# A change to a kernel

A Trainium2 kernel in raw Bass. Each change is traced through the code before it is run; then its result is given, and at the end why.

## The inputs

From the reference program:

~~~python
D_MODEL = 1024
BATCH = 1
SEQ = 256
DEPTH = 1
DIFF_HEADS = D_MODEL // 256
DIFF_QK_DIM = 64
DIFF_V_DIM = 2 * DIFF_QK_DIM
DIFF_WIDTH = DIFF_HEADS * DIFF_V_DIM
MOBA_HEADS = D_MODEL // 128
MOBA_HEAD_DIM = 64
MOBA_WIDTH = MOBA_HEADS * MOBA_HEAD_DIM
MOBA_BLOCK = 256
MOBA_TOPK = 3
MIX_WIDTH = DIFF_WIDTH + MOBA_WIDTH
Q_BLOCK = 128
DIFF_QK_COLS = DIFF_HEADS * 2 * DIFF_QK_DIM
IN_COLS = 2 * DIFF_QK_COLS + DIFF_WIDTH + 3 * MOBA_WIDTH
REL_BUCKETS = 32
REL_MAX_DIST = 128
N_BIAS_COLS = 2 * DIFF_HEADS + MOBA_HEADS
PEER_HEADS = 8
PEER_NKEYS = 128
PEER_N_EXPERTS = PEER_NKEYS * PEER_NKEYS
PEER_KEY_DIM = 128
PEER_TOPK = 16
PEER_CHUNK = 128
NORM_EPS = 1e-6
NEG_INF = -1e30
kernel_name = 'hymba_diffattn_moba_peer_block'
_drawn_inputs = setup_inputs
def setup_inputs(seed: int = 0) -> dict:
    key = jax.random.key(seed)
    ks = jax.random.split(key, 18)
    D = D_MODEL
    f32 = jnp.float32
    nrm = lambda k, shape, s: jax.random.normal(k, shape, f32) * s
    return {
        'x': nrm(ks[0], (BATCH, SEQ, D), 1.0),
        'c': nrm(ks[1], (BATCH, D), 1.0),
        'rel_bias': nrm(ks[2], (REL_BUCKETS, N_BIAS_COLS), 0.5),
        'w_ada': nrm(ks[3], (DEPTH, D, 6 * D), D ** -0.5),
        'b_ada': nrm(ks[4], (DEPTH, 6 * D), 0.02),
        'norm1_g': 1.0 + nrm(ks[5], (DEPTH, D), 0.05),
        'w_in': nrm(ks[6], (DEPTH, D, IN_COLS), D ** -0.5),
        'diff_lambda': nrm(ks[7], (DEPTH, 4, DIFF_QK_DIM), 0.1),
        'diff_subln_g': 1.0 + nrm(ks[8], (DEPTH, DIFF_V_DIM), 0.05),
        'w_out': nrm(ks[9], (DEPTH, MIX_WIDTH, D), MIX_WIDTH ** -0.5),
        'norm2_g': 1.0 + nrm(ks[10], (DEPTH, D), 0.05),
        'peer_wq': nrm(ks[11], (DEPTH, D, PEER_HEADS * 2 * PEER_KEY_DIM), D ** -0.5),
        'peer_keys': nrm(ks[12], (DEPTH, PEER_HEADS, 2, PEER_NKEYS, PEER_KEY_DIM), PEER_KEY_DIM ** -0.5),
        'peer_u': nrm(ks[13], (DEPTH, PEER_N_EXPERTS, D), D ** -0.5),
        'peer_v': nrm(ks[14], (DEPTH, PEER_N_EXPERTS, D), PEER_HEADS ** -0.5),
        'final_g': 1.0 + nrm(ks[15], (D,), 0.05),
    }
def setup_inputs(seed=0):
    import zlib
    import numpy as np
    out = dict(_drawn_inputs(seed))
    spreads = {}
    factors = {}
    for name, (base, spread) in spreads.items():
        noise = np.random.default_rng([zlib.crc32(name.encode()), seed]).standard_normal(out[name].shape)
        drawn = base * np.exp(spread * noise) if base else spread * noise
        out[name] = __import__('jax').numpy.asarray(drawn.astype(out[name].dtype))
    for name, factor in factors.items():
        out[name] = (out[name] * factor).astype(out[name].dtype)
    return out
~~~

## The kernel

This version passes the check below. Parts that the changes do not touch are left out, as marked.

~~~python
from contextlib import ExitStack
import concourse.bass as bass
from concourse import mybir
P = 128
D = 1024
SEQ = 256
DC = D // P
TT = SEQ // P
DIFF_HEADS = 4
MOBA_HEADS = 8
DH = 64
GW = 256
MAPS = 2 * DIFF_HEADS + MOBA_HEADS
# ... lines 14 to 16 left out
HEADS = 8
TOPK = 16
HK = HEADS * TOPK
KEYS = 128
LISTS = 2 * HEADS
BLOCKS = 128
STREAM = 2 * BLOCKS
# ... lines 24 to 30 stand in the diff
TURN_AT = 46
GATE_AT = 52
GT = 4
PT = 2
# ... lines 35 to 38 left out
EPS = 1e-6
MASKED = -1e30
LAMBDA_INIT = 0.8 - 0.6
QK_SCALE = DH ** -0.5
TABLE = P - 1 + SEQ
LOG_BUCKETS = [16, 19, 21, 24, 27, 31, 35, 40, 46, 52, 59, 67, 77, 87, 99, 113]
PIECE = DC * D
# ... lines 46 to 56 left out
def hybrid_peer_layer(nc, x, c_col, c_row, rel_t, w_mod, w_gate, cols, b_row, lam, final_g,
                      w_in, w_out, wq, keys_t, u_t, v_b, out):
    base = (nc.sbuf_base + 31) // 32 * 32
    with ExitStack() as ctx:
        ctx.enter_context(nc.sbuf_tensor("arena", [P, 52900], F32))
        def at(name, word, shape, dt=F32):
            return nc.alloc_sbuf_tensor_at(name, shape, dt, offset=base + 4 * word)
        def sem(name):
            return ctx.enter_context(nc.semaphore(name))
        R = [0, PIECE, 2 * PIECE, 3 * PIECE, 4 * PIECE]
        RAW0, X0, M0, G20, S0 = 40960, 45056, 47104, 51200, 52224
        act = at("act", 0, [P, BLOCKS, SEQ])
        sc1_w = at("sc1_w", R[0], [P, DC, D])
        sh1_w = at("sh1_w", R[2], [P, DC, D])
        g1_w = at("g1_w", R[4], [P, DC, D])
# ... lines 72 to 80 stand in the diff
        logit = at("logit", R[1] + 4096, [P, 2, 2, SEQ])
        prob = at("prob", R[1] + 5120, [P, 2, 2, SEQ])
        probT = at("probT", R[1] + 6144, [P, 2, 4, P])
        g1b = at("g1b", R[1] + 7168, [P, D])
        qk = at("qk", R[3], [P, 2 * PAIRS, SEQ])
        nat = at("nat", R[3] + 4096, [P, TT, D])
        acc = at("acc", R[3] + 6144, [P, D])
        crow = at("crow", R[3] + 7168, [P, D])
# ... lines 89 to 106 left out
        h2r = at("h2r", R[4] + 4096, [P, 2, DC, SEQ], F32R)
# ... lines 108 to 112 left out
        lam_in = at("lam_in", RAW0, [P, 4 * DH])
# ... lines 114 to 117 left out
        hT = at("hT", RAW0 + 2048, [P, DC, SEQ])
        xs = at("xs", X0, [P, TT, D])
        bias = at("bias", M0, [P, MAPS, SEQ])
        diff_out = at("diff_out", M0, [P, TT, 512])
        head_junk = at("head_junk", M0 + 1024, [P, TT * DIFF_HEADS, P])
        keys = at("keys", M0 + 2048, [P, LISTS, KEYS])
# ... lines 124 to 137 left out
        def sm(name, shape):
            n = 1
            for s in shape[1:]:
                n *= s
            t = at(name, small[0], shape)
            small[0] += (n + 7) // 8 * 8
            return t
        ccol = sm("ccol", [P, DC])
        cact = sm("cact", [P, DC])
        small_cols = sm("small_cols", [P, 6 * DC + 1])
# ... lines 148 to 150 left out
        a1 = sm("a1", [P, 2, DC])
        a2 = sm("a2", [P, 2, DC])
        sq = sm("sq", [P, 3, TT])
        rstd = sm("rstd", [P, 3, TT])
        sq_cols = sm("sq_cols", [P, TT, D // GW])
        sub08 = sm("sub08", [P, 1])
# ... lines 157 to 163 stand in the diff
        rlam = sm("rlam", [P, TT * DIFF_HEADS])
        hsq = sm("hsq", [P, TT * DIFF_HEADS])
        hrs = sm("hrs", [P, TT * DIFF_HEADS])
        assert small[0] <= S0 + 676
# ... lines 168 to 180 stand in the diff
        bias_in = [sem(f"bias_in{n}") for n in range(2)]
        const_ready, ones_ready, pool_step = map(sem, ("const_ready", "ones_ready", "pool_step"))
        cact_ready, squared, rooted, diag_ready, lam_exp, lam_ready = map(
            sem, ("cact_ready", "squared", "rooted", "diag_ready", "lam_exp", "lam_ready"))
        v_step = sem("v_step")
        ada_step = sem("ada_step")
# ... lines 187 to 194 stand in the diff
        pT_ready, pT_out, pv_done, pv_out, head_sq, nat_ready = map(
            sem, ("pT_ready", "pT_out", "pv_done", "pv_out", "head_sq", "nat_ready"))
        mixT_ready, mix_high, mix_split, x1_ready = map(sem, ("mixT_ready", "mix_high", "mix_split", "x1_ready"))
        x2T_ready, h2T_even, h2T_odd, h2_high, h2_split = map(
            sem, ("x2T_ready", "h2T_even", "h2T_odd", "h2_high", "h2_split"))
        q_out, s_ready, s_out = map(sem, ("q_out", "s_ready", "s_out"))
        gate_max, gate_exp, chosen_ready, cT_ready, cT_out = map(
            sem, ("gate_max", "gate_exp", "chosen_ready", "cT_ready", "cT_out"))
        high_ready, pool_low, vector_low, block_used, act_out, late_act = map(
            sem, ("high_ready", "pool_low", "vector_low", "block_used", "act_out", "late_act"))
        second_ready, onehot_ready, gates_ready, gates_used, gates_out = map(
            sem, ("second_ready", "onehot_ready", "gates_ready", "gates_used", "gates_out"))
# ... lines 207 to 219 stand in the diff
        def done_at(a):
            return [g for g, e, third in steps_at(a) if (e, third) == (1, 2)]
        def early(g, a):
# ... lines 223 to 225 left out
        ADA = ["g1", "sc2", "sh2", "g2"]
        ada_w = {"g1": g1_w, "sc2": sc2_w, "sh2": sh2_w, "g2": g2_w}
        def unit(a):
            return a // 8, a // 2 % TT, a // 4 % 2 * 2 + a % 2
        def score_banks(a):
# ... lines 231 to 236 stand in the diff
            return (4, 5, 2, 3)[g % 4]
        def gated_before(n):
            return GT * min(max(n - GATE_AT, 0), NG)
        def g_bank(g):
# ... lines 241 to 248 stand in the diff
        def _(sp):
            def load(name, dst, src):
# ... lines 251 to 282 stand in the diff
            sp.wait_ge(acc_ready, 1)
            load("wo", full["wo"], w_out)
            sp.wait_ge(group_done, N_IN)
            load("sh2", sh2_w, w_mod[2])
            sp.wait_ge(acc_ready, 2)
            load("wq0", full["wq0"], wq[0])
            sp.wait_ge(logits_ready, UNITS)
            load("keys", keys, keys_t)
            sp.wait_ge(acc_ready, 3)
            load("wq1", full["wq1"], wq[1])
            sp.wait_ge(x1_ready, N_OUT)
            load("g2", g2_w, w_gate[1])
            sp.wait_ge(rows_ready, 3)
# ... lines 296 to 309 left out
        def _(pool):
            pool.dma_start(rel[:, :], rel_t).then_inc(rel_in, 16)
            nc.gpsimd.iota(iota[:, :], [[1, P]], base=0, channel_multiplier=0,
                           allow_small_or_imprecise_dtypes=True).then_inc(const_ready, 1)
            nc.gpsimd.memset(ident[:, :], 0.0).then_inc(pool_step, 1)
            pool.wait_ge(pool_step, 1)
            nc.gpsimd.affine_select(out=ident[:, :], in_=ident[:, :], compare_op=ALU.not_equal, fill=1.0,
                                    base=0, pattern=[[-1, P]], channel_multiplier=1).then_inc(const_ready, 1)
            nc.gpsimd.memset(table[:, 0:P - 1], MASKED).then_inc(table_built, 1)
            pool.wait_ge(rel_in, 16)
            half = REL_BUCKETS // 2
            nc.gpsimd.tensor_copy(table[:, P - 1:P - 1 + half], rel[:, 0:half]).then_inc(table_built, 1)
            for n, lo in enumerate(LOG_BUCKETS):
                hi = (LOG_BUCKETS + [SEQ])[n + 1]
                nc.gpsimd.tensor_copy(table[:, P - 1 + lo:P - 1 + hi],
                                      rel[:, half + n:half + n + 1].broadcast_to([MAPS, hi - lo])
# ... lines 326 to 339 stand in the diff
                                            high_slot(w)[:, :, e * P:(e + 1) * P].bitcast(F32), ALU.subtract
                                            ).then_inc(group_low, 1)
            for n in range(POOL_LOW):
                pool.wait_ge(high_ready, n + 1)
                nc.gpsimd.tensor_tensor(lo_t[n % RAW][:, :], raw[n % RAW][:, :], hi_t[:, n % HI, :].bitcast(F32),
# ... lines 345 to 369 stand in the diff
            def high_columns(dst, a, b, nth, place, src_ready, even, odd, done):
# ... lines 371 to 377 stand in the diff
                sc.wait_ge(odd, b + 1)
                nc.scalar.activation(dst[:, 0, c:c + 2, :], hT[:, c:c + 2, :], ACT.Copy).then_inc(done, 1)
# ... lines 380 to 386 stand in the diff
                        sc.wait_ge(table_out, 16)
                    nc.scalar.activation(v[:, :, n:n + GW], src.rearrange("p (t n) -> p t n", t=TT), ACT.Copy
                                         ).then_inc(proj_out, 1)
                else:
                    n += PAIRS if kind == "k" else 0
                    nc.scalar.activation(qk[:, n:n + 2, :].rearrange("p a s -> p (a s)"), src, ACT.Copy,
                                         scale=QK_SCALE if kind == "q" else 1.0).then_inc(proj_out, 1)
            def exps(a):
# ... lines 395 to 398 left out
                for m in range(2):
                    nc.scalar.activation(prob[:, a % 2, m, 0:nk], logit[:, a % 2, m, 0:nk], ACT.Exp,
                                         bias=nmax[:, a, m:m + 1], accum_out=psum_[:, a, m:m + 1]
                                         ).then_inc(exp_done, 1)
            def pT_copy(a):
                moba, t, _ = unit(a)
                n = (t + 1) * (1 + moba)
                sc.wait_ge(pT_ready, a + 1)
                if a >= 2:
# ... lines 408 to 422 stand in the diff
                    for g in (done_at(a - 1) if a else []):
                        if g + 2 < N_IN and not early(g, a - 1):
                            high_group(g + 2)
# ... lines 426 to 443 left out
            for b in (2, 3):
                sc.wait_ge(mixT_ready, 2 * b + 2)
                nc.scalar.activation(hh[:, 0, 2 * b:2 * b + 2, :], bank[b].rearrange("p (c s) -> p c s", c=2),
                                     ACT.Copy).then_inc(mix_high, 1)
            high_group(WO + 2)
            high_group(WO + 3)
            for g in range(N_OUT):
# ... lines 451 to 453 left out
                cols = slice(g * GW, (g + 1) * GW)
                for t in range(TT):
                    nc.scalar.activation(nat[:, t, cols], xs[:, t, cols], ACT.Square,
                                         accum_out=sq_cols[:, t, g:g + 1]).then_inc(squared, 1)
            sc.wait_ge(var_ready, 3)
# ... lines 459 to 465 stand in the diff
                                     ACT.Copy).then_inc(q_out, 1)
                if WQ + g + 2 < len(GROUPS):
                    high_group(WQ + g + 2)
            warm_table(0, ACT.Gelu)
            def high(n):
# ... lines 471 to 473 left out
                nc.scalar.activation(hi_t[:, n % HI, :], raw[n % RAW][:, :], ACT.Copy).then_inc(high_ready, 1)
# ... lines 475 to 528 left out
        def _(pe):
            def to_columns(src, done, chunks, place, scaled=False):
                for c in chunks:
                    for t in range(TT):
                        b, col = place(c)
                        dst, here = bank[b][:, col + t * P:col + (t + 1) * P], src[:, t, c * P:(c + 1) * P]
                        if scaled:
                            last = nc.tensor.matmul(dst, here, diag[:, t, :], start=True, stop=True)
                        else:
                            last = nc.tensor.transpose(dst, here, ident[:, :])
                    last.then_inc(done, 1)
            def mod_row(src, half, dst):
                return nc.tensor.matmul(dst, ones[:, :], src[:, half * 512:half * 512 + 512], start=True, stop=True)
            def group_step(w, x, dst, rows, e, third, x_split=None):
                name, col = GROUPS[w]
                high, low = high_slot(w), low_of[name]
                out = dst[:, e * 256:(e + 1) * 256]
# ... lines 546 to 552 stand in the diff
                        for part in range(2):
                            if rows:
                                nc.tensor.matmul(out, x[:, part, c, here], high[:, c, :],
                                                 start=(c == 0 and part == 0), stop=False)
                            else:
# ... lines 558 to 564 stand in the diff
                                                start=False, stop=(c == DC - 1))
                    else:
                        last = nc.tensor.matmul(out, low[:, c, col + e * P:col + (e + 1) * P], x[:, 0, c, :],
                                                start=False, stop=(c == DC - 1))
                if e == 1:
                    last.then_inc(group_done, 1)
            def group(w, x, dst, rows, x_split=None):
                for e in range(2):
# ... lines 573 to 583 stand in the diff
                moba, t, j = unit(a)
                j += DIFF_HEADS * moba
# ... lines 586 to 588 left out
                for m in range(2):
                    rows = slice(m * DH, (m + 1) * DH)
                    last = nc.tensor.matmul(bank[score_banks(a)[m]][:, 0:nk], qk[rows, j, t * P:(t + 1) * P],
                                            qk[rows, PAIRS + j, 0:nk], start=True, stop=True)
                last.then_inc(scores_ready, 1)
            def transposes(a):
                moba, t, _ = unit(a)
                if moba:
                    pe.wait_ge(exp_done, 2 * (a + 1))
                else:
# ... lines 599 to 604 stand in the diff
                    for kb in range(t + 1):
                        n = m * (t + 1) + kb
                        last = nc.tensor.transpose(bank[pT_bank(a)][:, n * P:(n + 1) * P],
                                                   prob[:, a % 2, m, kb * P:(kb + 1) * P], ident[:, :])
                last.then_inc(pT_ready, 1)
# ... lines 610 to 616 stand in the diff
                for m in range(1 + moba):
                    w, c0 = (DH, (2 * j + m) * DH) if moba else (P, j * P)
                    v0 = 512 * moba + c0
                    for kb in range(t + 1):
# ... lines 621 to 627 stand in the diff
                for step in steps_at(a) if a < LATE else []:
                    proj_step(*step)
                if a in (10, 11):
# ... lines 631 to 633 left out
                    mod_row(acc[:, :], a - 10, bank[5]).then_inc(rows_ready, 1)
                transposes(a)
                if a < LATE:
                    if a % 4 == 3:
                        pe.wait_ge(proj_out, 3 * (a // 4 + 1) + 2)
                    scores(a + 1)
                if a == LATE - 1:
                    pe.wait_ge(proj_out, N_IN)
# ... lines 642 to 647 left out
            to_columns(nat, mixT_ready, range(DC // 2), place_pairs)
            pe.wait_ge(nat_ready, 2 * TT)
# ... lines 650 to 656 stand in the diff
                if g >= 4:
                    pe.wait_ge(q_out, g - 3)
                group(WQ + g, h2r, bank[4 + g % 4], False, h2_split if g == 0 else None)
                if g == 5:
                    pe.wait_ge(acc_ready, 4)
                    for half in range(2):
                        last = mod_row(acc_g2, half, bank[half])
                    last.then_inc(rows_ready, 1)
            pe.wait_ge(loaded["keys"], 16)
            for g in range(TT * LISTS // 4):
# ... lines 667 to 671 left out
                for e in range(4):
                    l = 4 * four + e
                    last = nc.tensor.matmul(bank[s_bank(g)][:, e * P:(e + 1) * P], qT[:, l, t * P:(t + 1) * P],
# ... lines 675 to 751 left out
        def _(ve):
            steps = [0]
            ada_steps = [0]
            def link(ins):
                steps[0] += 1
                ins.then_inc(v_step, 1)
                ve.wait_ge(v_step, steps[0])
            def add_chunk(dst, w, c, done=None):
                if c == 0:
                    ins = nc.vector.tensor_scalar(dst[:, :], w[:, 0, :], cact[:, 0:1], None, ALU.mult)
                else:
                    ve.wait_ge(ada_step, ada_steps[0])
                    ins = nc.vector.scalar_tensor_tensor(out=dst[:, :], in0=w[:, c, :], scalar=cact[:, c:c + 1],
# ... lines 765 to 770 left out
            def mod_chunk(w, a, kind, col, c):
                return nc.vector.tensor_tensor_reduce(out=w[:, c, :], in0=w[:, c, :], in1=crow[:, :], scale=1.0,
                                                      scalar=bcol[:, col, c:c + 1], op0=ALU.mult, op1=ALU.add,
                                                      accum_out=a[:, kind, c:c + 1])
# ... lines 775 to 784 left out
            def root(n, nth, count):
                ve.wait_ge(squared, count)
                if n == 1:
                    link(nc.vector.tensor_reduce(sq[:, 1, :], sq_cols[:, :, :], AX.X, ALU.add))
                nc.vector.tensor_scalar(sq[:, n, :], sq[:, n, :], 1.0 / D, EPS, ALU.mult, ALU.add
                                        ).then_inc(var_ready, 1)
                ve.wait_ge(rooted, nth)
                link(nc.vector.reciprocal(rstd[:, n, :], rstd[:, n, :]))
                for t in range(TT):
                    nc.vector.tensor_scalar(diag[:, t, :], ident[:, :], rstd[:, n, t:t + 1], None, ALU.mult
                                            ).then_inc(diag_ready, 1)
            def modulate(a, n, c):
                nc.vector.scalar_tensor_tensor(out=a[:, 0, c], in0=a[:, 0, c], scalar=1.0, in1=gain[:, n, c],
                                               op0=ALU.add, op1=ALU.mult).then_inc(mod_ready, 1)
            def odd_chunk(a, b, nth, place, src_ready, odd):
# ... lines 800 to 806 stand in the diff
                two = slice(2 * b, 2 * b + 2)
                ve.wait_ge(high, b + 1)
# ... lines 809 to 855 stand in the diff
            nc.vector.tensor_scalar(sub08[:, :], sub, 1.0 - LAMBDA_INIT, None, ALU.mult)
            def logits(a):
# ... lines 858 to 866 left out
                nc.vector.tensor_tensor(logit[:, a % 2, :, 0:nk], banks[:, b0:b0 + 2, 0:nk],
                                        bias[:, m0:m0 + 2, 0:nk][:, :, ::-1], ALU.add).then_inc(logits_ready, 1)
# ... lines 869 to 871 left out
            def combine(a):
# ... lines 873 to 879 left out
                nc.vector.scalar_tensor_tensor(out=prob[:, a % 2, 0, 0:nk], in0=prob[:, a % 2, 0, 0:nk],
                                               scalar=rsum[:, a, 0:1], in1=prob[:, a % 2, 1, 0:nk],
                                               op0=ALU.mult, op1=ALU.add).then_inc(attn_ready, 1)
            def row_add(n, src, dst):
                ve.wait_ge(rows_ready, n)
# ... lines 885 to 891 stand in the diff
                    ada(k, range(c + n, c + n + 1))
            for a in range(8):
# ... lines 894 to 929 left out
            for b in range(DC // 2):
                src = bank[b].rearrange("p (c s) -> p c s", c=2)
# ... lines 932 to 943 left out
            for g in range(N_OUT):
                cols = slice(g * GW, (g + 1) * GW)
                ve.wait_ge(group_done, WO + g + 1)
                link(nc.vector.tensor_tensor(nat[:, :, cols], bank[4 + g].rearrange("p (t n) -> p t n", t=TT),
# ... lines 948 to 958 stand in the diff
            ada(3, range(DC))
            ve.wait_ge(g2row_in, 16)
            ve.wait_ge(rows_ready, 3)
            link(nc.vector.tensor_tensor(g2b[:, :], banks[:, 0:2, :].rearrange("p b n -> p (b n)"), g2b[:, :], ALU.add))
            nc.vector.tensor_scalar(g2b[:, :], g2b[:, :], 1.0 / GATE_SCALE, None, ALU.mult).then_inc(rows_read, 1)
            def top16(vals, idx, src, n):
                for k in range(0, TOPK, 8):
                    for l in range(n):
                        last = nc.vector.max(vals[:, l, k:k + 8], src(l))
                    link(last)
                    for l in range(n):
                        last = nc.vector.max_index(idx[:, l, k:k + 8], vals[:, l, k:k + 8], src(l))
                    link(last)
                    if k + 8 < TOPK:
                        for l in range(n):
                            last = nc.vector.match_replace(src(l), vals[:, l, k:k + 8], src(l), -3.0e38)
# ... lines 975 to 1074 left out
            for t in range(TT):
                ve.wait_ge(peer_ready, t + 1)
                link(nc.vector.tensor_tensor(peer[:, t, :], banks[:, 2 * t:2 * t + 2, :].rearrange("p b n -> p (b n)"),
                                             g2b[:, :], ALU.mult))
# ... lines 1079 to 1085 stand in the diff
                link(nc.vector.reciprocal(rstd[:, 2, t:t + 1], rstd[:, 2, t:t + 1]))
                nc.vector.scalar_tensor_tensor(out=xs[:, t, :], in0=xs[:, t, :], scalar=rstd[:, 2, t:t + 1],
                                               in1=final_gb[:, :], op0=ALU.mult, op1=ALU.mult
# ... lines 1089 to 1105 left out
    rows = {
        "x": np.asarray(x)[0],
        "c_col": column(np.asarray(c)[0]),
        "rel_t": np.ascontiguousarray(np.asarray(rel_bias)[:, maps].T),
        "c_row": np.ascontiguousarray(np.asarray(c).reshape(1, D)),
        "w_mod": np.ascontiguousarray(np.asarray(w_ada)[0].reshape(D, 6, DC, P).transpose(1, 3, 2, 0)[[0, 1, 3, 4]]),
# ... lines 1112 to 1131 left out
~~~

## The check

Each version is built for the chip and then run in the instruction-level simulator with its race detector on. The run must end, and the outputs must be finite and agree with the reference within bounds. A version can fail by a data race, a semaphore race, a deadlock, NaN or inf, wrong values, a read of memory that it has not written, or a refusal by the build. The simulator fills memory that was never written with NaN and refuses most reads of bytes that still belong to an earlier tile. The race detector takes semaphore waits and drains, with what follows from them, as order. Queue order serves between TensorE's matmuls and transposes, except in the row-tile case below; on another engine it does not order a compute instruction's write after an earlier compute instruction's read, whatever the distance. It also counts as data races, when nothing orders them, two engines on one PSUM bank and 32-partition quadrant, reads included; two matmuls from different row tiles of one tiling mode into one bank and quadrant; and two Pool instructions in which different Q7 cores both read or both write the same 16 partitions, the cores being counted from each operand's start partition. A wait on an engine's compute instruction covers its earlier compute instructions. Most reads of SBUF or PSUM bytes last written under another tensor's name are refused, padding included.

## Change 1, to the kernel above

~~~diff
--- before.py
+++ after.py
@@ -24,7 +24,7 @@
 RAW = 5
 HI = 3
 WS = 3
-PARTS = 4
+WHOLE = 6
 LATE = 13
 EXP_AT = 38
 POOL_LOW = 46
@@ -72,9 +72,10 @@
         sc2_w = at("sc2_w", R[0], [P, DC, D])
         sh2_w = at("sh2_w", R[2], [P, DC, D])
         g2_w = at("g2_w", R[1], [P, DC, D])
-        place = {"win0": R[4], "win1": R[0], "win2": R[2], "wo": R[4], "wq0": R[0], "wq1": R[2]}
-        full = {n: at(n, w, [P, DC, D]) for n, w in place.items()}
-        low_of = {n: at(n + "_low", w, [P, DC, D], F32R) for n, w in place.items()}
+        place = {"win0": R[4], "win1a": R[1] + 4096, "win1b": R[0], "win2": R[2], "wo": R[4], "wq0": R[0], "wq1": R[2]}
+        wide_of = {n: D // 2 if n in ("win1a", "win1b") else D for n in place}
+        full = {n: at(n, w, [P, DC, wide_of[n]]) for n, w in place.items()}
+        low_of = {n: at(n + "_low", w, [P, DC, wide_of[n]], F32R) for n, w in place.items()}
         high_of = [at("high0", R[3] + 4096, [P, DC, GW], F32R), at("high1", RAW0 + 2048, [P, DC, GW], F32R),
                    at("high2", R[3], [P, DC, GW], F32R), at("high3", R[3] + 2048, [P, DC, GW], F32R)]
         hh = at("hh", R[1], [P, 2, DC, SEQ], F32R)
@@ -157,7 +158,7 @@
         lsum = sm("lsum", [P, 2])
         lexp = sm("lexp", [P, 2])
         neglam = sm("neglam", [P, 1])
-        warm = sm("warm", [P, 2])
+        warm = sm("warm", [P, 3])
         nmax = sm("nmax", [P, UNITS, 2])
         psum_ = sm("psum_", [P, UNITS, 2])
         rsum = sm("rsum", [P, UNITS, 2])
@@ -168,13 +169,14 @@
         banks = ctx.enter_context(nc.psum_tensor("banks", [P, 8, 512], F32))
         bank = [banks[:, n, :] for n in range(8)]
         scratch = nc.dram_tensor("bias_table", [MAPS, TABLE], F32, kind="Internal")
-        x_in, c_in, small_in, lam_sem, rel_in, g1row_in, g2row_in, fin_in = map(
-            sem, ("x_in", "c_in", "small_in", "lam_sem", "rel_in", "g1row_in", "g2row_in", "fin_in"))
-        PIECES = [(0, 2), (2, 4), (4, 6), (6, 7), (7, 8)]
-        shift_in = [sem(f"shift_in{e}") for e in range(len(PIECES))]
-        scale_in = [sem(f"scale_in{e}") for e in range(len(PIECES))]
-        win_in = {n: [sem(f"{n}_in{g}") for g in range(D // GW)] for n in ("win0", "win1")}
-        names = ("win2", "g1", "sc2", "sh2", "wo", "wq0", "g2", "wq1", "keys")
+        c_in, small_in, lam_sem, rel_in, g1row_in, g2row_in, fin_in = map(
+            sem, ("c_in", "small_in", "lam_sem", "rel_in", "g1row_in", "g2row_in", "fin_in"))
+        x_in = [sem(f"x_in{t}") for t in range(TT)]
+        shift_in = [sem(f"shift_in{c}") for c in range(DC)]
+        scale_in = [sem(f"scale_in{c}") for c in range(DC)]
+        win0_in = [sem(f"win0_in{c}") for c in range(DC)]
+        win1a_in = [sem(f"win1a_in{c}") for c in range(DC)]
+        names = ("win1b", "win2", "g1", "sc2", "sh2", "wo", "wq0", "g2", "wq1", "keys")
         loaded = {n: sem(f"loaded_{n}") for n in names}
         raw_full = [sem(f"raw_full{n}") for n in range(RAW)]
         table_built, table_out, out_done = map(sem, ("table_built", "table_out", "out_done"))
@@ -187,8 +189,9 @@
         crow_in, crow_ready, sc1_ready, sh1_ready, mod_ready = map(
             sem, ("crow_in", "crow_ready", "sc1_ready", "sh1_ready", "mod_ready"))
         var_ready, acc_ready, rows_ready, rows_read = map(sem, ("var_ready", "acc_ready", "rows_ready", "rows_read"))
-        xT_ready, hT_even, hT_odd, h_high, h_split, proj_out = map(
-            sem, ("xT_ready", "hT_even", "hT_odd", "h_high", "h_split", "proj_out"))
+        rstd_ready, xn_ready = map(sem, ("rstd_ready", "xn_ready"))
+        xT_ready, hT_ready, h_high, h_split, proj_out = map(
+            sem, ("xT_ready", "hT_ready", "h_high", "h_split", "proj_out"))
         group_high, group_low, group_done = map(sem, ("group_high", "group_low", "group_done"))
         scores_ready, logits_ready, max_ready, exp_done, attn_ready = map(
             sem, ("scores_ready", "logits_ready", "max_ready", "exp_done", "attn_ready"))
@@ -207,13 +210,14 @@
         wh_ready, wl_ready, peer_ready, x2_ready, final_ready = map(
             sem, ("wh_ready", "wl_ready", "peer_ready", "x2_ready", "final_ready"))
         block = ctx.enter_context(nc.Block())
-        GROUPS = [(n, col) for n in ("win0", "win1", "win2", "wo", "wq0", "wq1") for col in range(0, D, GW)]
+        GROUPS = [(n, col) for n in ("win0", "win1a", "win1b", "win2", "wo", "wq0", "wq1")
+                  for col in range(0, wide_of[n], GW)]
         N_IN, N_OUT = 12, 4
         WO, WQ = N_IN, N_IN + N_OUT
         GIVES = [(kind, n * (GW if kind == "v" else 2)) for n in range(4) for kind in "qkv"]
-        STEPS = [(g, e, third) for g in range(N_IN) for e in range(2) for third in range(3)]
-        FIRST = 15
-        FILL = [5, 4, 5, 4, 5, 4, 4, 4, 5, 4, 4, 5, 4]
+        STEPS = [(g, e, third) for g in range(WHOLE, N_IN) for e in range(2) for third in range(3)]
+        FIRST = 3
+        FILL = [3, 2, 3, 2, 3, 2, 3, 3, 2, 3, 2, 3, 2]
         assert FIRST + sum(FILL) == len(STEPS) and len(FILL) == LATE
         def steps_at(a):
             return STEPS[FIRST + sum(FILL[:a]):FIRST + sum(FILL[:a + 1])]
@@ -231,6 +235,10 @@
             return (3, 4) if a > LATE and (a - LATE) % 2 else (0, 1)
         def pT_bank(a):
             return 5 if a > LATE and (a - LATE) % 2 else 2
+        def whole_bank(g):
+            return (0, 1, 2, 5, 6, 7)[g]
+        def x_place(c):
+            return 3 + c % 4 // 2, c % 2 * SEQ
         def same_banks(a):
             return a if a <= LATE else a - 1
         def s_bank(g):
@@ -241,8 +249,6 @@
             return (6, 7, 2, 3)[g % 4]
         def place_pairs(c):
             return c // 2, c % 2 * SEQ
-        def place_h(c):
-            return c // 4 * 2 + c % 2, c % 4 // 2 * SEQ
         def place_h2(c):
             return (c + 4) % 8, 0
         @block.sync
@@ -251,32 +257,40 @@
                 sp.dma_start(dst[:, :, :], src).then_inc(loaded[name], 16)
             sp.dma_start(crow[:, :], c_row.broadcast_to([P, D])).then_inc(crow_in, 16)
             sp.dma_start(ccol[:, :], c_col).then_inc(c_in, 16)
-            sp.dma_start(small_cols[:, :], cols).then_inc(small_in, 16)
-            sp.dma_start(lam_in[:, :], lam.broadcast_to([P, 4 * DH])).then_inc(lam_sem, 16)
-            sp.dma_start(xs[:, :, :], x.rearrange("(t p) d -> p t d", p=P)).then_inc(x_in, 16)
-            for e, (lo, hi) in enumerate(PIECES):
-                sp.dma_start(sh1_w[:, lo:hi, :], w_mod[0][:, lo:hi, :]).then_inc(shift_in[e], 16)
-                sp.dma_start(sc1_w[:, lo:hi, :], w_mod[1][:, lo:hi, :]).then_inc(scale_in[e], 16)
-            def load_groups(name, src):
-                for g in range(D // GW):
-                    c = slice(g * GW, (g + 1) * GW)
-                    sp.dma_start(full[name][:, :, c], src[:, :, c]).then_inc(win_in[name][g], 16)
+            for t in range(TT):
+                sp.dma_start(xs[:, t, :], x[t * P:(t + 1) * P, :]).then_inc(x_in[t], 16)
+            def load_mod(c):
+                sp.dma_start(sh1_w[:, c, :], w_mod[0][:, c, :]).then_inc(shift_in[c], 16)
+                sp.dma_start(sc1_w[:, c, :], w_mod[1][:, c, :]).then_inc(scale_in[c], 16)
+            def load_win(c):
+                sp.dma_start(full["win0"][:, c, :], w_in[0][:, c, :]).then_inc(win0_in[c], 16)
+                sp.dma_start(full["win1a"][:, c, :], w_in[1][:, c, 0:D // 2]).then_inc(win1a_in[c], 16)
             def load_bias(kind):
                 m = kind * UNITS // 2
                 sp.dma_start(bias[:, m:m + MAPS // 2, :],
                              bass.AP(tensor=scratch, offset=m * TABLE, ap=[[1, P], [TABLE, MAPS // 2], [1, SEQ]])
                              ).then_inc(bias_in[kind], 16)
-            load_groups("win0", w_in[0])
+            load_mod(0)
+            sp.dma_start(small_cols[:, :], cols).then_inc(small_in, 16)
+            load_win(0)
+            load_mod(1)
+            load_win(1)
+            sp.dma_start(lam_in[:, :], lam.broadcast_to([P, 4 * DH])).then_inc(lam_sem, 16)
+            load_mod(2)
+            for c in range(2, DC):
+                if c + 1 < DC:
+                    load_mod(c + 1)
+                load_win(c)
+            sp.wait_ge(sc1_ready, DC)
+            load("win1b", full["win1b"], w_in[1][:, :, D // 2:D])
             sp.wait_ge(table_out, 16)
             load_bias(0)
-            sp.wait_ge(sc1_ready, DC)
-            load_groups("win1", w_in[1])
             sp.wait_ge(sh1_ready, DC)
             load("win2", full["win2"], w_in[2])
             load_bias(1)
+            sp.wait_ge(group_done, WHOLE)
             sp.dma_start(g1b[:, :], b_row[0:1, :].broadcast_to([P, D])).then_inc(g1row_in, 16)
             sp.dma_start(g2b[:, :], b_row[1:2, :].broadcast_to([P, D])).then_inc(g2row_in, 16)
-            sp.wait_ge(group_done, 4)
             load("g1", g1_w, w_gate[0])
             sp.wait_ge(group_done, 8)
             load("sc2", sc2_w, w_mod[3])
@@ -326,14 +340,14 @@
                                       ).then_inc(table_built, 1)
             pool.wait_ge(table_built, 2 + len(LOG_BUCKETS))
             pool.dma_start(scratch.ap(), table[:, :]).then_inc(table_out, 16)
-            for w, (name, col) in enumerate(GROUPS):
+            for w, (name, col) in list(enumerate(GROUPS))[WHOLE:]:
                 if w == WO:
                     pool.wait_ge(pv_out, 1)
                     nc.gpsimd.tensor_tensor(head_junk[:, :, :].rearrange("p h d -> p (h d)"),
                                             diff_out[:, :, :].rearrange("p t d -> p (t d)"),
                                             diff_out[:, :, :].rearrange("p t d -> p (t d)"), ALU.mult
                                             ).then_inc(head_sq, 1)
-                pool.wait_ge(group_high, w + 1)
+                pool.wait_ge(group_high, w - WHOLE + 1)
                 for e in range(2):
                     c = slice(col + e * P, col + (e + 1) * P)
                     nc.gpsimd.tensor_tensor(low_of[name][:, :, c], full[name][:, :, c],
@@ -345,25 +359,27 @@
                                         ALU.subtract).then_inc(pool_low, 1)
         @block.scalar
         def _(sc):
-            sc.wait_ge(c_in, 16)
-            nc.scalar.activation(cact[:, :], ccol[:, :], ACT.Silu).then_inc(cact_ready, 1)
-            sc.wait_ge(crow_in, 16)
-            nc.scalar.activation(crow[:, :], crow[:, :], ACT.Silu).then_inc(crow_ready, 1)
-            sc.wait_ge(x_in, 16)
-            for t in range(TT):
-                nc.scalar.activation(nat[:, t, :], xs[:, t, :], ACT.Square, accum_out=sq[:, 0, t:t + 1]
-                                     ).then_inc(squared, 1)
-            sc.wait_ge(var_ready, 1)
-            nc.scalar.activation(rstd[:, 0, :], sq[:, 0, :], ACT.Sqrt).then_inc(rooted, 1)
-            sc.wait_ge(lam_ready, 2)
-            nc.scalar.activation(lexp[:, :], lsum[:, :], ACT.Exp).then_inc(lam_exp, 1)
             def warm_table(n, func):
                 sc.wait_ge(ones_ready, 1)
                 nc.scalar.activation(warm[:, n:n + 1], ones[:, 0:1], func)
+            sc.wait_ge(crow_in, 16)
+            nc.scalar.activation(crow[:, :], crow[:, :], ACT.Silu).then_inc(crow_ready, 1)
+            sc.wait_ge(c_in, 16)
+            nc.scalar.activation(cact[:, :], ccol[:, :], ACT.Silu).then_inc(cact_ready, 1)
+            warm_table(2, ACT.Sqrt)
+            sc.wait_ge(x_in[0], 16)
+            nc.scalar.activation(nat[:, 0, :], xs[:, 0, :], ACT.Square, accum_out=sq[:, 0, 0:1]).then_inc(squared, 1)
+            sc.wait_ge(var_ready, 1)
+            nc.scalar.activation(rstd[:, 0, :], sq[:, 0, :], ACT.Sqrt).then_inc(rooted, 1)
+            sc.wait_ge(rstd_ready, 1)
+            sc.wait_ge(squared, 1)
+            nc.scalar.activation(nat[:, 0, :], xs[:, 0, :], ACT.Copy, scale=rstd[:, 0, 0:1]).then_inc(xn_ready, 1)
             def high_group(w):
                 name, col = GROUPS[w]
-                sc.wait_ge(win_in[name][w % 4] if name in win_in else loaded[name], 16)
-                if w >= 2:
+                sc.wait_ge(loaded[name], 16)
+                if w == WHOLE + 1:
+                    sc.wait_ge(h_split, DC // 2)
+                if w > WHOLE:
                     sc.wait_ge(group_done, w - 1)
                 nc.scalar.activation(high_slot(w)[:, :, :], full[name][:, :, col:col + GW], ACT.Copy
                                      ).then_inc(group_high, 1)
@@ -371,7 +387,7 @@
                 c = 2 * b
                 sc.wait_ge(mod_ready, nth)
                 n, col = place(c)
-                sc.wait_ge(src_ready, c + 1 if place is place_h2 else c // 4 * 4 + 4)
+                sc.wait_ge(src_ready, c + 1)
                 nc.scalar.activation(hT[:, c, :], bank[n][:, col:col + SEQ], ACT.Identity, scale=a[:, 0, c:c + 1],
                                      bias=a[:, 1, c:c + 1]).then_inc(even, 1)
                 sc.wait_ge(even, b + 1)
@@ -380,7 +396,7 @@
             def proj_copy(g):
                 sc.wait_ge(group_done, g + 1)
                 kind, n = GIVES[g]
-                src = bank[4 - g % 2]
+                src = bank[whole_bank(g) if g < WHOLE else 4 - g % 2]
                 if kind == "v":
                     if g == 2:
                         sc.wait_ge(lam_ready, 2)
@@ -408,15 +424,22 @@
                     sc.wait_ge(pv_done, a - 1)
                 nc.scalar.activation(probT[:, a % 2, 0:n, :].rearrange("p n q -> p (n q)"),
                                      bank[pT_bank(a)][:, 0:n * P], ACT.Copy).then_inc(pT_out, 1)
+            for c in range(DC):
+                n, col = x_place(c)
+                sc.wait_ge(mod_ready, c + 1)
+                sc.wait_ge(xT_ready, c + 1)
+                nc.scalar.activation(hT[:, c, :], bank[n][:, col:col + SEQ], ACT.Identity, scale=a1[:, 0, c:c + 1],
+                                     bias=a1[:, 1, c:c + 1]).then_inc(hT_ready, 1)
             for b in range(DC // 2):
-                if b == DC // 2 - 1:
-                    high_group(0)
-                high_columns(hh, a1, b, b + 1, place_h, xT_ready, hT_even, hT_odd, h_high)
-            sc.wait_ge(h_split, DC // 2)
-            high_group(1)
-            for g in range(FIRST // 6):
+                sc.wait_ge(hT_ready, 2 * b + 2)
+                nc.scalar.activation(hh[:, 0, 2 * b:2 * b + 2, :], hT[:, 2 * b:2 * b + 2, :], ACT.Copy
+                                     ).then_inc(h_high, 1)
+            sc.wait_ge(lam_ready, 2)
+            nc.scalar.activation(lexp[:, :], lsum[:, :], ACT.Exp).then_inc(lam_exp, 1)
+            high_group(WHOLE)
+            for g in range(WHOLE):
                 proj_copy(g)
-                high_group(g + 2)
+            high_group(WHOLE + 1)
             for a in range(UNITS):
                 if a < LATE:
                     exps(a)
@@ -459,7 +482,7 @@
             nc.scalar.activation(rstd[:, 1, :], sq[:, 1, :], ACT.Sqrt).then_inc(rooted, 1)
             high_group(WQ + 1)
             for b in range(DC // 2):
-                high_columns(h2r, a2, b, PARTS + 1, place_h2, x2T_ready, h2T_even, h2T_odd, h2_high)
+                high_columns(h2r, a2, b, DC + 1, place_h2, x2T_ready, h2T_even, h2T_odd, h2_high)
             for g in range(LISTS // 2):
                 sc.wait_ge(group_done, WQ + g + 1)
                 nc.scalar.activation(qT[:, 2 * g:2 * g + 2, :].rearrange("p a s -> p (a s)"), bank[4 + g % 4],
@@ -546,7 +569,7 @@
                 here = slice(e * P, (e + 1) * P)
                 if third < 2:
                     if e == 0 and third == 0:
-                        pe.wait_ge(group_high, w + 1)
+                        pe.wait_ge(group_high, w - WHOLE + 1)
                     for c in range(third * DC // 2, (third + 1) * DC // 2):
                         if x_split is not None and e == 0 and c % 2 == 0:
                             pe.wait_ge(x_split, c // 2 + 1)
@@ -558,7 +581,7 @@
                                 nc.tensor.matmul(out, high[:, c, here], x[:, part, c, :],
                                                  start=(c == 0 and part == 0), stop=False)
                     return
-                pe.wait_ge(group_low, 2 * w + 2 if rows else 2 * w + 1 + e)
+                pe.wait_ge(group_low, 2 * (w - WHOLE) + (2 if rows else 1 + e))
                 for c in range(DC):
                     if rows:
                         last = nc.tensor.matmul(out, x[:, 0, c, here], low[:, c, col:col + GW],
@@ -573,11 +596,37 @@
                     for third in range(3):
                         group_step(w, x, dst, rows, e, third, x_split)
             def proj_step(g, e, third):
-                if g >= 2 and (e, third) == (0, 0):
+                if g >= WHOLE + 2 and (e, third) == (0, 0):
                     pe.wait_ge(proj_out, g - 1)
-                group_step(g, hh, bank[4 - g % 2], GIVES[g][0] == "v", e, third, h_split if g == 0 else None)
-            pe.wait_ge(diag_ready, TT)
-            to_columns(xs, xT_ready, range(DC), place_h, scaled=True)
+                group_step(g, hh, bank[4 - g % 2], GIVES[g][0] == "v", e, third, h_split if g == WHOLE else None)
+            def whole_chunk(c):
+                pe.wait_ge(hT_ready, c + 1)
+                pe.wait_ge(win0_in[c], 16)
+                for g in range(WHOLE):
+                    name, col = GROUPS[g]
+                    if name == "win1a" and col == 0:
+                        pe.wait_ge(win1a_in[c], 16)
+                    for e in range(2):
+                        out = bank[whole_bank(g)][:, e * 256:(e + 1) * 256]
+                        if GIVES[g][0] == "v":
+                            last = nc.tensor.matmul(out, hT[:, c, e * P:(e + 1) * P], full[name][:, c, col:col + GW],
+                                                    start=(c == 0 and e == 0), stop=(c == DC - 1),
+                                                    skip_group_check=True)
+                        else:
+                            last = nc.tensor.matmul(out, full[name][:, c, col + e * P:col + (e + 1) * P], hT[:, c, :],
+                                                    start=(c == 0 and e == 0), stop=(c == DC - 1),
+                                                    skip_group_check=True)
+                    if c == DC - 1:
+                        last.then_inc(group_done, 1)
+            pe.wait_ge(const_ready, 2)
+            pe.wait_ge(xn_ready, TT)
+            to_columns(nat, xT_ready, range(3), x_place)
+            for c in range(DC):
+                if c + 3 < DC:
+                    if c >= 1:
+                        pe.wait_ge(hT_ready, c)
+                    to_columns(nat, xT_ready, range(c + 3, c + 4), x_place)
+                whole_chunk(c)
             for step in STEPS[:FIRST]:
                 proj_step(*step)
             def scores(a):
@@ -599,6 +648,8 @@
                     pe.wait_ge(attn_ready, a + 1)
                 if a > 0:
                     pe.wait_ge(pT_out, same_banks(a))
+                if a == 0:
+                    pe.wait_ge(proj_out, 3)
                 if a == LATE + 1:
                     pe.wait_ge(rows_read, 2)
                 for m in range(1 + moba):
@@ -610,7 +661,9 @@
             def weigh(a):
                 moba, t, j = unit(a)
                 pe.wait_ge(pT_out, a + 1)
-                if a % 4 == 0:
+                if a == 0:
+                    pe.wait_ge(proj_out, WHOLE)
+                if a >= 8 and a % 4 == 0:
                     pe.wait_ge(proj_out, 3 * (a // 4 + 1))
                 if a == 8:
                     pe.wait_ge(pv_out, 1)
@@ -621,7 +674,6 @@
                         last = nc.tensor.matmul(bank[6 + t][:, c0:c0 + w], probT[:, a % 2, m * (t + 1) + kb, :],
                                                 v[:, kb, v0:v0 + w], start=(kb == 0), stop=(kb == t))
                 last.then_inc(pv_done, 1)
-            pe.wait_ge(const_ready, 2)
             pe.wait_ge(proj_out, 2)
             scores(0)
             for a in range(UNITS):
@@ -650,7 +702,7 @@
             to_columns(nat, mixT_ready, range(DC // 2, DC), place_pairs)
             for g in range(N_OUT):
                 group(WO + g, hh, bank[4 + g], True, mix_split if g == 0 else None)
-            pe.wait_ge(diag_ready, 2 * TT)
+            pe.wait_ge(diag_ready, TT)
             pe.wait_ge(x1_ready, N_OUT)
             to_columns(xs, x2T_ready, range(DC), place_h2, scaled=True)
             for g in range(LISTS // 2):
@@ -800,7 +852,7 @@
                 c = 2 * b + 1
                 ve.wait_ge(mod_ready, nth)
                 n, col = place(c)
-                ve.wait_ge(src_ready, c + 1 if place is place_h2 else c // 4 * 4 + 4)
+                ve.wait_ge(src_ready, c + 1)
                 nc.vector.tensor_scalar(hT[:, c, :], bank[n][:, col:col + SEQ], a[:, 0, c:c + 1], a[:, 1, c:c + 1],
                                         ALU.mult, ALU.add).then_inc(odd, 1)
             def rest(dst, b, high, done):
@@ -809,47 +861,39 @@
                 nc.vector.tensor_tensor(dst[:, 1, two, :], hT[:, two, :], dst[:, 0, two, :].bitcast(F32),
                                         ALU.subtract).then_inc(done, 1)
             nc.vector.memset(ones[:, :], 1.0).then_inc(ones_ready, 1)
+            ve.wait_ge(x_in[1], 16)
+            link(nc.vector.tensor_tensor_reduce(out=nat[:, 1, :], in0=xs[:, 1, :], in1=xs[:, 1, :], scale=1.0,
+                                                scalar=0.0, op0=ALU.mult, op1=ALU.add, accum_out=sq[:, 0, 1:2]))
+            ve.wait_ge(squared, 1)
+            nc.vector.tensor_scalar(sq[:, 0, :], sq[:, 0, :], 1.0 / D, EPS, ALU.mult, ALU.add
+                                    ).then_inc(var_ready, 1)
+            ve.wait_ge(rooted, 1)
+            nc.vector.reciprocal(rstd[:, 0, :], rstd[:, 0, :]).then_inc(rstd_ready, 1)
+            ve.wait_ge(rstd_ready, 1)
+            nc.vector.tensor_scalar(nat[:, 1, :], xs[:, 1, :], rstd[:, 0, 1:2], None, ALU.mult).then_inc(xn_ready, 1)
+            def mod_columns(c):
+                ve.wait_ge(shift_in[c], 16)
+                mod_chunk(sh1_w, a1, 1, 1, c).then_inc(sh1_ready, 1)
+                ve.wait_ge(scale_in[c], 16)
+                mod_chunk(sc1_w, a1, 0, 0, c).then_inc(sc1_ready, 1)
+                ve.wait_ge(sh1_ready, c + 1)
+                ve.wait_ge(sc1_ready, c + 1)
+                modulate(a1, 0, slice(c, c + 1))
+            ve.wait_ge(small_in, 16)
+            ve.wait_ge(crow_ready, 1)
+            for c in range(2):
+                mod_columns(c)
             ve.wait_ge(lam_sem, 16)
             for n in range(2):
                 nc.vector.tensor_tensor_reduce(out=lam_t[:, n, :], in0=lam_in[:, 2 * n * DH:(2 * n + 1) * DH],
                                                in1=lam_in[:, (2 * n + 1) * DH:(2 * n + 2) * DH], scale=1.0,
                                                scalar=0.0, op0=ALU.mult, op1=ALU.add,
                                                accum_out=lsum[:, n:n + 1]).then_inc(lam_ready, 1)
-            ve.wait_ge(const_ready, 2)
-            root(0, 1, TT)
+            for c in range(2, DC):
+                mod_columns(c)
             ve.wait_ge(cact_ready, 1)
-            def shift(e):
-                ve.wait_ge(shift_in[e], 16)
-                for c in range(*PIECES[e]):
-                    mod_chunk(sh1_w, a1, 1, 1, c).then_inc(sh1_ready, 1)
-            def scale(e):
-                ve.wait_ge(scale_in[e], 16)
-                for c in range(*PIECES[e]):
-                    mod_chunk(sc1_w, a1, 0, 0, c).then_inc(sc1_ready, 1)
-            def first_pair(b):
-                ve.wait_ge(sc1_ready, 2 * b + 2)
-                modulate(a1, 0, slice(2 * b, 2 * b + 2))
-                odd_chunk(a1, b, b + 1, place_h, xT_ready, hT_odd)
-            ve.wait_ge(small_in, 16)
-            ve.wait_ge(crow_ready, 1)
-            shift(0)
-            scale(0)
-            shift(1)
-            first_pair(0)
-            scale(1)
-            rest(hh, 0, h_high, h_split)
-            shift(2)
-            first_pair(1)
-            scale(2)
-            rest(hh, 1, h_high, h_split)
-            shift(3)
-            first_pair(2)
-            scale(3)
-            shift(4)
-            rest(hh, 2, h_high, h_split)
-            scale(4)
-            first_pair(3)
-            rest(hh, 3, h_high, h_split)
+            for b in range(DC // 2):
+                rest(hh, b, h_high, h_split)
             ve.wait_ge(lam_exp, 1)
             link(nc.vector.scalar_tensor_tensor(out=neglam[:, :], in0=lexp[:, 1:2], scalar=-LAMBDA_INIT,
                                                 in1=lexp[:, 0:1], op0=ALU.add, op1=ALU.subtract))
@@ -885,7 +929,7 @@
                 ve.wait_ge(g1row_in, 16)
                 nc.vector.tensor_tensor(dst, src, dst, ALU.add).then_inc(rows_read, 1)
             ve.wait_ge(bias_in[0], 16)
-            SUMS = {6: (0, 0), 7: (0, 2), 8: (0, 4), 9: (0, 6), 10: (1, 0), 11: (1, 2), 12: (1, 4), 15: (1, 6)}
+            SUMS = {4: (0, 0), 5: (0, 2), 6: (0, 4), 7: (0, 6), 8: (1, 0), 9: (1, 2), 10: (1, 4), 11: (1, 6)}
             def sums(a, n):
                 if a in SUMS:
                     k, c = SUMS[a]
@@ -948,11 +992,11 @@
                                              spread(g1b[:, cols], 1, TT), ALU.mult))
                 nc.vector.tensor_tensor(xs[:, :, cols], xs[:, :, cols], nat[:, :, cols], ALU.add
                                         ).then_inc(x1_ready, 1)
-            root(1, 3, TT + TT * N_OUT)
+            root(1, 3, 1 + TT * N_OUT)
             ve.wait_ge(acc_ready, 3)
             modulate(a2, 1, slice(0, DC))
             for b in range(DC // 2):
-                odd_chunk(a2, b, PARTS + 1, place_h2, x2T_ready, h2T_odd)
+                odd_chunk(a2, b, DC + 1, place_h2, x2T_ready, h2T_odd)
                 if b:
                     rest(h2r, b - 1, h2_high, h2_split)
             rest(h2r, DC // 2 - 1, h2_high, h2_split)
@@ -1079,7 +1123,7 @@
                 nc.vector.tensor_tensor(xs[:, t, :], xs[:, t, :], peer[:, t, :], ALU.add).then_inc(x2_ready, 1)
             ve.wait_ge(fin_in, 16)
             for t in range(TT):
-                ve.wait_ge(squared, TT + TT * N_OUT + t + 1)
+                ve.wait_ge(squared, 1 + TT * N_OUT + t + 1)
                 nc.vector.tensor_scalar(sq[:, 2, t:t + 1], sq[:, 2, t:t + 1], 1.0 / D, EPS, ALU.mult, ALU.add
                                         ).then_inc(var_ready, 1)
                 ve.wait_ge(rooted, 4 + t)
~~~

### Trace

1. The diff, in order.
   - Constants: `PARTS` goes, `WHOLE = 6` comes.
   - Weights: `win1` splits into `win1a` (R[1]+4096) and `win1b` (R[0]), each 512 columns wide.
   - `warm` grows to 3 columns.
   - Semaphores: `x_in` is per token half. `shift_in`, `scale_in`, `win0_in` and `win1a_in` are per chunk. `rstd_ready`, `xn_ready` and `hT_ready` are new.
   - Groups 0 to 5 leave the high/low scheme, with new `STEPS`, `FIRST` and `FILL`.
   - New `whole_bank` (0,1,2,5,6,7) and `x_place` (banks 3,4) replace `place_h`.
   - SP: loads reordered, and `g1b`/`g2b` moved behind `group_done` 6.
   - Pool: low parts start at group 6.
   - Scalar: half of the normalisation, all of hT, then hh.
   - PE: `whole_chunk`, interleaved transposes, waits on `proj_out` and `group_high` shifted.
   - Vector: the other token half, per-chunk modulation, removed `const_ready` and `root(0)`, counts changed, `SUMS` earlier.

2. Arena overlaps. `win1a` takes words 12288 to 16383, the bytes of `logit`, `prob`, `probT` and `g1b`. The first `logit` write follows `scores(0)`, which PE issues after every `whole_chunk`, and the `g1b` load waits `group_done` 6. `win1b` takes words 0 to 4095 of `sc1_w` and waits `sc1_ready, DC`. `hh` (8192 to 12287) touches neither. `g1_w` over `win0` comes after `group_done` 6 in SP order. `sc2_w` at R[0] waits `group_done, 8`, which covers groups 6 and 7 in `win1b`. These close.

3. Row normalisation. Scalar squares `xs[:, 0, :]` into `nat[:, 0, :]`. Vector does half 1 and links. Vector waits `squared, 1`, scales `sq` and raises `var_ready`. Scalar takes the root, and vector inverts it and raises `rstd_ready`. Scalar rewrites `nat[:, 0, :]` only after `rstd_ready` 1 and `squared` 1, so its own earlier write is ordered. Vector's rewrite of half 1 follows its link and `rstd_ready`. PE waits `xn_ready, TT` = 2. Closed.

4. Does removing vector's `ve.wait_ge(const_ready, 2)` leave its later reads of `ident` open? PE waits `const_ready` 2 before the transposes, scalar waits `xT_ready`, and vector waits `h_high`. That chain orders the Pool writes before `root(1, ...)`.

5. Counts. `squared` is 1 + 8 = 9 before `root(1, ...)`, matching `1 + TT * N_OUT`. `mod_ready` is 8 from a1 plus 1 from a2, matching `DC + 1`. `diag_ready` now gets only 2, and PE waits `TT` = 2. `STEPS` has 6 × 6 = 36 entries; `FILL` sums to 33, plus 3 gives 36.

6. Whole matmuls. For c = 0, e = 0 `start` is true and clears the bank's written bits. e = 1 has `start` false and overwrites, since its bits are clear. c = 1 to 7 accumulate. The Trainium skill gives exactly this idiom for two groups with disjoint columns of one bank. Each g has its own bank, and the transposes use banks 3 and 4, so nothing clears the sums between. The orientations match `proj_copy`: q and k give features × tokens, v gives tokens × features.

7. Transpose placement. `x_place` gives c = 0 → bank 3 column 0; c = 1 → bank 3 column 256; c = 2 → bank 4 column 0; c = 3 → bank 4 column 256; c = 4 → bank 3 column 0; c = 7 → bank 4 column 256. Bank 3 thus holds chunks 0 and 1 together.
   PE first runs `to_columns(nat, xT_ready, range(3), x_place)`. In `to_columns`, `last.then_inc(done, 1)` stands inside the chunk loop, so `xT_ready` becomes 1 when chunk 0 is complete. PE then writes chunk 1 to bank 3 columns 256 to 511 with no wait.
   Scalar for c = 0 runs `sc.wait_ge(mod_ready, 1)` and `sc.wait_ge(xT_ready, c + 1)`, then reads `bank[n][:, col:col + SEQ]` = bank 3 columns 0 to 255.
   Does anything order that read against PE's write of chunk 1? `mod_ready` is raised by vector after its DMA and modulation waits, none of which concerns the chunk 1 transpose. `xT_ready` ≥ 1 covers chunk 0 only. PE waits for no `hT_ready` before chunk 1. Nothing orders them, and both touch all four quadrants of bank 3. The Trainium skill's PSUM page says that a PE write and a ScalarE read of one bank and quadrant collide even at disjoint columns.

8. The loop's remaining trips. At c = 0 PE writes chunk 3 into bank 4 with no wait, because `if c >= 1` is false, while scalar may read chunk 2 of bank 4 once `xT_ready` ≥ 3. At c = 1 PE waits `hT_ready` 1 and writes chunk 4 into bank 3. Scalar's read of chunk 1 in bank 3 raises `hT_ready` to 2 and may still be running. At c = 4 PE waits `hT_ready` 4 and writes chunk 7 to bank 4, where chunk 6 already lies under `xT_ready` 7. Scalar's read of chunk 6 comes after `hT_ready` 6, and no wait puts chunk 7's write before it. The wait `hT_ready, c` before chunk c + 3 protects the overwritten columns (chunk c − 1), not the bank. The removed code waited `c // 4 * 4 + 4`, so both chunks of a bank were complete before a read.

9. Later bank reuse. `scores(0)` on banks 0 and 1 waits `proj_out` 2, `transposes(0)` on bank 2 waits 3, and `weigh(0)` on bank 6 waits 6. Group 6 goes to bank 4 and group 7 to bank 3 after `hT_ready` 8. Closed.

10. Can it hang? By the step totals group 6 ends at a = 0, group 7 at a = 3, 8 at 5, 9 at 7, 10 at 10 and 11 at 12. Group 8 starts at a = 3, and `high_group(8)` comes at scalar's a = 1 at the latest. Group 9 starts at a = 6, group 10 at a = 8 and group 11 at a = 10, each after its high copy can be made. `scores(8)` needs `proj_out` 8 and `scores(12)` needs 11, both reachable. `early` is left out, but nothing printed forms a cycle.

11. hT reuse. `high_slot` is left out. Should group 7 take `high1`, the bytes of hT, `high_group(7)` waits `h_split` 4 and `group_done` 6, which cover vector's and PE's reads. `lam_t`'s place is left out, so scalar's later `lam_ready` wait cannot be judged.

12. Weighing. Allocation, counts, accumulation flags and progress hold up in the printed lines. The shared banks of `x_place` do not: scalar's read of chunk 0 in bank 3 and PE's write of chunk 1 in bank 3 have no order in either direction, from the first hT chunk on, and chunk 4 against chunk 1 repeats it. The values would probably be right in a lenient run, but a bank-level race detector is expected to report the conflict first.

Verdict before the run: it fails with a data race (chance of passing: 5 in 100).

### Result

The version failed with a data race.

~~~text
PsumBankConflict: PSUM bank conflict (core 0): Activation READ(banks) and the earlier PE WRITE(banks) both use PSUM bank 3, partitions 0-31, and nothing orders them: the earlier instruction is PE instruction #4 and engine Activation is only synchronized with PE instructions through #2.
Prior Instruction I-2798 :  PE Matmult out=[dt.float32@banks_set+1920:[[4096, 128], [1, 128]]] in=[dt.float32@ident_135_set:[[128, 128], [1, 128]], dt.float32@nat_80_set+1152:[[2048, 128], [1, 128]]] start_tensor_calc=True stop_tensor_calc=True is_transpose=True tile_size=(128, 128) tile_position=(0, 0)  update:S[xT_ready]++1
Current Instruction I-935 : ACT Activation wait:S[xT_ready]>=1 out=[dt.float32@hT_119_set:[[2048, 128], [1, 256]]] in=[dt.float32@banks_set+1536:[[4096, 128], [1, 256]], dt.float32@a1_141_set+8:[[16, 128], [1, 1]], dt.float32@a1_141_set:[[16, 128], [1, 1]], 0] func=ActivationFunctionType.Identity  update:S[hT_ready]++1
~~~

## Trying a fix

Steps 7 and 8 found this fault. The PE write at `banks` element 1920 is bank 3, column 384: chunk 1, token half 1, PE instruction #4. The Activation read at 1536, wait `xT_ready` 1, covers chunk 0 only, through #2. Each pending chunk needs its own bank.

~~~diff
--- before.py
+++ after.py
@@ -239,5 +239,5 @@
             return (0, 1, 2, 5, 6, 7)[g]
         def x_place(c):
-            return 3 + c % 4 // 2, c % 2 * SEQ
+            return 3 + c % 2, 0
         def same_banks(a):
             return a if a <= LATE else a - 1
@@ -621,10 +621,9 @@
             pe.wait_ge(const_ready, 2)
             pe.wait_ge(xn_ready, TT)
-            to_columns(nat, xT_ready, range(3), x_place)
+            to_columns(nat, xT_ready, range(2), x_place)
             for c in range(DC):
-                if c + 3 < DC:
-                    if c >= 1:
-                        pe.wait_ge(hT_ready, c)
-                    to_columns(nat, xT_ready, range(c + 3, c + 4), x_place)
+                if c + 2 < DC:
+                    pe.wait_ge(hT_ready, c + 1)
+                    to_columns(nat, xT_ready, range(c + 2, c + 3), x_place)
                 whole_chunk(c)
             for step in STEPS[:FIRST]:
~~~

Chunk c alone occupies bank 3 or 4. Scalar reads it after `xT_ready` c + 1, and PE writes chunk c + 2 there only after `hT_ready` c + 1. Both first chunks are issued beforehand, so no wait cycle forms; counts stay at eight. Group 6 and 7 still follow `hT_ready` 8. The main risk is a second fault hidden by the first, likely in left-out placements or the new progress order. Chance of passing: 79 in 100.

The patched version passed the check.

The run confirms the cure under the check; it was not run on a chip. With one chunk per bank, each read and refill is ordered. "Each pending chunk needs its own bank" is too strong: two could share one if scalar waited for both and PE refilled only after both were read. The patch gives up a chunk of lookahead: the transposes of chunk c + 2 wait for scalar's read of chunk c. They may still overlap scalar's read of chunk c + 1, which lies in the other bank.

## Why change 1 failed

The deciding rule, one bank and quadrant for one engine at a time unless ordered, is in the message, the stated check and the Trainium skill's PSUM page.

Before the change `c // 4 * 4 + 4` held the read until both chunks of the bank were there. On a chip an actual overlap raises `PSUM_COLLISION` and mostly gives the reader wrong data, by that page.

The trace in hindsight. The forecast before the first run was right, and step 7 decided it. Step 8 rightly extends the fault to chunks 3, 4 and 7; chunks 5 and 6 have it too, since `hT_ready, c` protects only the overwritten columns. The patched version closes all of them.

Recounted: `FILL` sums to 33, with 3 gives 36; `squared` 9; `mod_ready` 9; group 11 ends at a = 12. Step 11 rested on the left-out `high_slot` and `lam_t`, step 10 on the left-out `early`; the patched version, which keeps those lines, settles these doubts for the check.

To carry over. When a bulk PSUM transpose is turned into a per-chunk pipeline, count how many chunks share a bank and quadrant. Check that each read by another engine is ordered, in one direction or the other, against every write to that bank and quadrant, not only against writes to its own columns.
